# A change to a kernel

A Trainium2 kernel in raw Bass. Each change is traced through the code before it is run; then its result is given, and at the end why.

## The inputs

From the reference program:

~~~python
D_MODEL = 1024
BATCH = 1
SEQ = 512
DEPTH = 2
N_A_LAYERS = DEPTH // 2
N_B_LAYERS = DEPTH - N_A_LAYERS
A_HEADS = 8
A_HEAD_DIM = D_MODEL // A_HEADS
MOBA_BLOCK = 256
MOBA_TOPK = 3
MOBA_Q_CHUNK = 64
B_HEADS = 8
QK_NOPE_DIM = 128
QK_ROPE_DIM = 64
V_HEAD_DIM = D_MODEL // B_HEADS
Q_LORA_RANK = D_MODEL // 2
KV_LORA_RANK = D_MODEL // 4
MLA_Q_BLOCK = 128
D_FF = ((8 * D_MODEL // 3 + 255) // 256) * 256
ROPE_THETA = 10000.0
NORM_EPS = 1e-6
N_SUBLAYER_NORMS = 6
kernel_name = "yoco_moba_mla_macaron_sandwich"
_drawn_inputs = setup_inputs
def setup_inputs(seed: int = 0) -> dict:
    key = jax.random.key(seed)
    ks = jax.random.split(key, 20)
    def w(k, shape, fan_in):
        return jax.random.normal(k, shape, jnp.float32) * fan_in ** -0.5
    def gain(k, shape):
        return 1.0 + 0.02 * jax.random.normal(k, shape, jnp.float32)
    return {
        'x': jax.random.normal(ks[0], (BATCH, SEQ, D_MODEL), jnp.float32),
        'norm_gains': gain(ks[1], (DEPTH, N_SUBLAYER_NORMS, D_MODEL)),
        'ffn_w1': w(ks[2], (DEPTH, 2, D_MODEL, D_FF), D_MODEL),
        'ffn_w3': w(ks[3], (DEPTH, 2, D_MODEL, D_FF), D_MODEL),
        'ffn_w2': w(ks[4], (DEPTH, 2, D_FF, D_MODEL), D_FF),
        'moba_w_qkv': w(ks[5], (N_A_LAYERS, D_MODEL, 3 * A_HEADS * A_HEAD_DIM), D_MODEL),
        'moba_w_o': w(ks[6], (N_A_LAYERS, A_HEADS * A_HEAD_DIM, D_MODEL), A_HEADS * A_HEAD_DIM),
        'mla_w_dq': w(ks[7], (N_B_LAYERS, D_MODEL, Q_LORA_RANK), D_MODEL),
        'mla_q_norm': gain(ks[8], (N_B_LAYERS, Q_LORA_RANK)),
        'mla_w_uq': w(ks[9], (N_B_LAYERS, Q_LORA_RANK, B_HEADS * (QK_NOPE_DIM + QK_ROPE_DIM)), Q_LORA_RANK),
        'mla_w_o': w(ks[10], (N_B_LAYERS, B_HEADS * V_HEAD_DIM, D_MODEL), B_HEADS * V_HEAD_DIM),
        'kv_in_norm': gain(ks[11], (D_MODEL,)),
        'w_dkv_kr': w(ks[12], (D_MODEL, KV_LORA_RANK + QK_ROPE_DIM), D_MODEL),
        'kv_norm': gain(ks[13], (KV_LORA_RANK,)),
        'w_ukv': w(ks[14], (KV_LORA_RANK, B_HEADS * (QK_NOPE_DIM + V_HEAD_DIM)), KV_LORA_RANK),
    }
def setup_inputs(seed=0):
    import zlib
    import numpy as np
    out = dict(_drawn_inputs(seed))
    spreads = {}
    factors = {'mla_q_norm': 8.0, 'kv_in_norm': 5.434, 'kv_norm': 5.03}
    for name, (base, spread) in spreads.items():
        noise = np.random.default_rng([zlib.crc32(name.encode()), seed]).standard_normal(out[name].shape)
        drawn = base * np.exp(spread * noise) if base else spread * noise
        out[name] = jnp.asarray(drawn.astype(out[name].dtype))
    for name, factor in factors.items():
        out[name] = (out[name] * factor).astype(out[name].dtype)
    return out
~~~

## The kernel

This version passes the check below. Parts that the changes do not touch are left out, as marked.

~~~python
from contextlib import ExitStack
import concourse.bass as bass
from concourse import mybir
ALU = mybir.AluOpType
ACT = mybir.ActivationFunctionType
F32 = mybir.dt.float32
F32R = mybir.dt.float32r
AX_X = mybir.AxisListType.X
P = 128
SLOTS = 4
UT = 8
NEG = -3.0e38
def yoco_kernel(nc: bass.Bass, x, norm_gains, ffn_w1, ffn_w3, ffn_w2, moba_w_qkv, moba_w_o, mla_w_dq,
                mla_q_norm, mla_w_uq, mla_w_o, kv_in_norm, w_dkv_kr, kv_norm, w_ukv,
                rope_a, rope_r, out):
    _, S, D = x.shape
    L, _, _, FF = ffn_w1.shape
    KD = D // P
    KF = FF // P
    TS = S // P
    HEADS = moba_w_o.shape[1] // P
    QR = mla_w_dq.shape[2]
    KQ = QR // P
# ... lines 24 to 34 left out
    FS, KH = 6, KD // 2
# ... lines 36 to 48 left out
    U0 = [sum(len(s) for s in stages[:i]) for i in range(len(stages))]
    R0 = [sum(results[:i]) for i in range(len(stages))]
# ... lines 51 to 57 left out
    for st in FFN_STAGE:
# ... lines 59 to 65 left out
    (N_PRE0, N_F0, N_PRE1, N_MOBA, N_PRE2, N_F1, N_PRE3, N_CKV, N_F2, N_PRE4, N_CQ, N_MLA, N_PRE5, N_F3) = range(14)
    POST_FFN, POST_WO = (N_F0, N_F1, N_F2, N_F3), (N_MOBA, N_MLA)
    TAIL = [TAIL_FFN if n in POST_FFN else TAIL_WO if n in POST_WO else () for n in range(14)]
    LAST = [len(tail) for tail in TAIL]
# ... lines 70 to 76 left out
    EV0 = [sum(2 if i in POST_FFN + POST_WO else 1 for i in range(n)) for n in range(15)]
    RT0 = [EV0[n] - (n > N_PRE4) for n in range(14)]
# ... lines 79 to 82 left out
    HT = TS // 2
    def half(e):
        return slice(e * HALF, (e + 1) * HALF)
    SQ_SCALE = [D ** -0.5] * 14
    SQ_SCALE[N_CKV] = SQ_SCALE[N_CQ] = KVR ** -0.5
    assert D == 32 * 32 and KVR == 16 * 16 and QR == 2 * KVR
    X_LOAD, X_F0, X_MOBA, X_F1, X_F2, X_MLA, X_F3 = range(7)
    GROUPS, OUT_GROUPS = ((0, 2), (2, 5), (5, KD)), tuple((k, k + 2) for k in range(0, KD, 2))
    X0 = [0] + [KD // 2 + 2 * len(GROUPS) * i for i in range(6)]
    XG0 = [2 * KD * i + (KD if i > 3 else 0) for i in range(6)]
# ... lines 93 to 98 left out
    with ExitStack() as ctx:
# ... lines 100 to 113 left out
        xg = sb("xg", [P, 2, KD, S], F32R)
        y = at("y", [P, KD, S], F32, xg_base + 4 * KD * S)
        raw = sb("raw", [P, SLOTS, UT, P])
        wh = sb("wh", [P, SLOTS, UT, P], F32R)
        wl = sb("wl", [P, SLOTS, UT, P], F32R)
# ... lines 119 to 123 left out
        Rb = sb("Rb", [P, S])
        sumsq = sb("sumsq", [P, S])
        usum = at("usum", [P, 4, HALF], F32, rb_at)
        T = [sb(f"tmp{i}", [P, S]) for i in range(4)]
# ... lines 128 to 130 left out
        ident = sb("ident", [P, P])
# ... lines 132 to 135 left out
        rtok = sb("rtok", [P, TS])
# ... lines 137 to 162 left out
        cosR = over("cosR", [P, S])
        sinR = over("sinR", [P, S])
# ... lines 165 to 179 left out
        oT = over("oT", [P, 2, HEADS, S], F32R)
# ... lines 181 to 183 left out
        rope_q = (T[1], T[0], T[2])
        rope_k = tuple(at(f"rope_k{i}", [P, S], F32, o)
# ... lines 186 to 188 left out
        BANK = [(0, 2 * P), (0, 0), (1, 0), (2, 0)]
        PIECES = [(0,), (1,), (2, 3)]
        acc = [ctx.enter_context(nc.psum_tensor(f"acc{i}", [P, S], F32)) for i in range(4)]
        duo = [ctx.enter_context(nc.psum_tensor(f"duo{i}", [P, 2 * S], F32)) for i in range(2)]
        aux, *sco = [duo[i][:, o:o + S] for i in range(2) for o in (0, S)]
        norm_bank = (aux, sco[0])
        piece_bank = (acc[2], acc[3], acc[2])
        x_bank = (*sco, aux)
        xt_bank, yt_bank = acc, (sco[1], sco[2], aux, acc[0])
        def square_buf(n, i):
# ... lines 199 to 206 stand in the diff
            return ((acc[2], acc[3], acc[0], acc[1]), (sco[1], sco[2], acc[2], acc[3]))[e]
# ... lines 208 to 214 stand in the diff
        wo_bank = (acc[0], acc[1], sco[1], sco[2])
        def sem(name):
            return ctx.enter_context(nc.semaphore(name))
        raw_full = [sem(f"raw_full{i}") for i in range(SLOTS)]
# ... lines 219 to 226 left out
        w_lo = sem("w_lo")
        unit_done = sem("unit_done")
        head_psum = sem("head_psum")
        half_psum = sem("half_psum")
        evacuated = sem("evacuated")
# ... lines 232 to 240 left out
        xg_ready = sem("xg_ready")
# ... lines 242 to 247 left out
        rtok_ready = sem("rtok_ready")
        r_psum = sem("r_psum")
        r_ready = sem("r_ready")
# ... lines 251 to 267 left out
        mask_ready = sem("mask_ready")
        table_ready = sem("table_ready")
        swapped = sem("swapped")
        roped = sem("roped")
        part_hi = sem("part_hi")
        part_lo = sem("part_lo")
        vT_psum = sem("vT_psum")
        v_hi = sem("v_hi")
        v_lo = sem("v_lo")
        score_psum = sem("score_psum")
        softmax_step = sem("softmax_step")
        nmx_ready = sem("nmx_ready")
        exp_ready = sem("exp_ready")
        prob_ready = sem("prob_ready")
# ... lines 282 to 286 left out
        o_lo = sem("o_lo")
# ... lines 288 to 294 left out
        def f32(ap):
            return ap.bitcast(F32)
# ... lines 297 to 306 left out
        def tile_banks(j):
            return acc[j], duo[j][:].rearrange("p (a s) -> p a s", s=HALF)
        def x_quarters():
            return ((slice(0, KH), half(0)), (slice(KH, KH + 2), half(0)), (slice(KH + 2, KD), half(0)),
                    (slice(KH, KD), half(1)))
        def out_part(i):
# ... lines 313 to 319 stand in the diff
            return lambda k: (cqT[:, 0, k], cqT[:, 1, k])
        mla_rr = {("k", 0): KQ, ("r", 0): KQ + 1, ("v", 0): KQ + 2, ("q", 0): KQ + 3}
        for h in range(1, HEADS):
            for a in ("r",) * (h % 2 == 0) + ("q", "k", "v"):
                mla_rr[a, h // 2 if a == "r" else h] = KQ + len(mla_rr)
# ... lines 325 to 336 left out
        def _(sp):
            def slot_free(u):
                if isinstance(u, int) and u < SLOTS:
                    return
                sp.wait_ge(w_lo, u - SLOTS + 1)
# ... lines 342 to 387 left out
            def plain(u0, w, cols):
                for n, c in enumerate(cols):
                    slot_free(u0 + n)
                    load((u0 + n) % SLOTS, 0, w[:, :, c:c + P])
            def shared_kv():
                dkv = kpn(w_dkv_kr)
                plain(KV_U0, dkv, range(0, KVR, P))
                for part in range(2):
                    u = KV_U0 + KK + part
                    slot_free(u)
                    sp.dma_start(raw[:, u % SLOTS, 0:UT // 2, 0:ROPE],
                                 dkv[:, part * UT // 2:(part + 1) * UT // 2, KVR:KVR + ROPE]
                                 ).then_inc(raw_full[u % SLOTS], 16)
            def load_x(e):
                for c in range(HT * e, HT * (e + 1)):
# ... lines 403 to 409 stand in the diff
            plain(U0[5], kpn(mla_w_dq[0]), range(0, QR, P))
            uq, ukv = kpn(mla_w_uq[0]), kpn(w_ukv)
            u = U0[5] + KQ
            for g in range(HEADS // 2):
                slot_free(u)
                for c, src in rope_columns(HQ * 2 * g + P, HQ * (2 * g + 1) + P):
                    sp.dma_start(raw[:, u % SLOTS, 0:KQ, c:c + ROPE], uq[:, :, src:src + ROPE]
                                 ).then_inc(raw_full[u % SLOTS], 16)
# ... lines 418 to 431 left out
            for i in range(4):
                sp.wait_ge(copied_dve, i + 1)
                c, cols = out_part(i)
# ... lines 435 to 482 left out
        def _(act):
            s = nc.scalar
            COPY, SQUARE, EXP, SILU = ACT.Copy, ACT.Square, ACT.Exp, ACT.Silu
            def load_table(function):
                s.activation(warm, neghalf[:, 0:2], function)
# ... lines 488 to 492 left out
            def split(u):
                if u < NU:
                    split_hi(u % SLOTS, units[u][0], u, landed[u])
# ... lines 496 to 509 left out
            def tail_square(n, u_end, e, i):
# ... lines 511 to 515 left out
                s.activation(last_square(n, i)[:, half(e)], tail_banks(n, e)[i][:, half(e)], SQUARE,
                             scale=SQ_SCALE[n]).then_inc(sq_last, 1)
            def tail_y(n, e, i, g_post):
                y_tile(TAIL[n][i], tail_banks(n, e)[i], g_post, half(e))
            def x_hi(t, e, m, groups, gcol):
                group = [k for k, (a, b) in enumerate(groups) if a <= m < b][0]
                act.wait_ge(x_ready, X0[t] + len(groups) * e + group + 1)
                s.activation(xg[:, 0, m, half(e)], xT[:, m, half(e)], COPY,
                             scale=gains[:, gcol + m:gcol + m + 1]).then_inc(xhi_ready, 1)
            def x_squares(t, n, e):
# ... lines 526 to 528 left out
                for k in range(0, KD, KD // 2):
                    s.activation(sqs[:, k:k + KD // 2, half(e)], xT[:, k:k + KD // 2, half(e)], SQUARE,
                                 scale=SQ_SCALE[n]).then_inc(sq_ready, 1)
            def x_update(t, n, g_post, u, gcol, n_pre):
                last = LAST[n] - 1
# ... lines 534 to 557 left out
            def ffn(st, n_post, g_pre, g_post, kv=None):
# ... lines 559 to 609 left out
                def x_part(i):
                    ks, cols = x_quarters()[i]
# ... lines 612 to 680 left out
            def exchange(products, count, bufs=rope_q):
                act.wait_ge(products, count)
                for i, o in ((P // 2, 0), (0, P // 2)):
                    s.activation(bufs[2][o:o + P // 2], bufs[0][i:i + P // 2], COPY).then_inc(swapped, 1)
# ... lines 685 to 689 left out
            def softmax_exp(n):
                act.wait_ge(nmx_ready, n + 1)
                if n > 1:
                    act.wait_ge(probT_psum, 3 * (n - 1))
                for c in range(TS):
                    bank, o = BANK[c]
                    s.activation(prob_of(n, c), sco[bank][:, o:o + (c + 1) * P], EXP,
                                 bias=nmx[:, c:c + 1], scale=A_SCALE if n < HEADS else qscale[:, c:c + 1],
                                 accum_out=psums[:, c:c + 1]).then_inc(exp_ready, 1)
            def probT_split(n, pieces):
                for b in pieces:
                    act.wait_ge(probT_psum, 3 * n + b + 1)
                    for src, at_ in piece_parts(b):
                        ins = s.activation(probT[:, 0, at_], src, COPY)
                    ins.then_inc(probT_hi, 1)
            def probT_zeros():
                s.activation(probT[:, :, TOFF[TS - 1] - P:TOFF[TS - 1]],
                             ident[:].unsqueeze(1).broadcast_to([P, 2, P]), COPY, scale=0.0)
            def o_split(n):
# ... lines 709 to 716 stand in the diff
                    if m:
                        split(u + m + SLOTS)
                    else:
                        v = u + SLOTS
                        act.wait_ge(raw_full[v % SLOTS], landed[v])
                        act.wait_ge(unit_done, u + 1)
                        for k, signal in ((0, wo_hi), (KH, w_hi)):
                            s.activation(wh[:, v % SLOTS, k:k + KH], raw[:, v % SLOTS, k:k + KH], COPY
                                         ).then_inc(signal, 1)
                    act.wait_ge(unit_done, u + m + 1)
                    square(n, m, wo_bank[m][:])
                    y_tile(m, wo_bank[m], g_post)
# ... lines 729 to 738 left out
            for e in range(2):
# ... lines 740 to 745 left out
                for m in range(KD):
# ... lines 747 to 754 left out
                    s.activation(xg[:, 0, m, half(e)], xT[:, m, half(e)], COPY,
                                 scale=gains[:, m:m + 1]).then_inc(xhi_ready, 1)
# ... lines 757 to 761 left out
                x_squares(X_LOAD, N_PRE0, e)
            split(4)
            split(5)
# ... lines 765 to 815 stand in the diff
            s.dma_start(sinT[:], rope_r[1]).then_inc(table_in, 16)
            out_proj(u + 3 * HEADS, N_MOBA, gain(0, 3, 0))
            x_update(X_MOBA, N_MOBA, gain(0, 3, 0), U0[2], gain(0, 4, 0), N_PRE2)
            split(U0[2] + 4)
# ... lines 820 to 828 left out
            for w in (KV_U0 + KK, KV_U0 + KK + 1):
                act.wait_ge(raw_full[w % SLOTS], landed[w])
                act.wait_ge(unit_done, w - SLOTS + 1)
# ... lines 832 to 866 left out
            def exchanged(gg, i):
                act.wait_ge(evacuated, r + mla_rr["r", gg] + 1)
                exchange_head(ROPE * i)
            def rotated(gg, i):
                act.wait_ge(roped, 2 * HEADS + 2 + gg)
                part(qrT[ROPE * i:ROPE * (i + 1), i], T[3][ROPE * i:ROPE * (i + 1)])
# ... lines 873 to 936 left out
            for i in range(4):
                act.wait_ge(x_psum, KD + KD // 2 + i + 1)
                c, cols = out_part(i)
                s.activation(xout[:, 1, c, cols], xt_bank[i][:], COPY).then_inc(copied_act, 1)
        @block.vector
        def _(dve):
# ... lines 943 to 947 left out
            def split(u):
                if u < NU:
                    split_lo(u % SLOTS, units[u][0], u)
# ... lines 951 to 983 left out
            def x_group(t, n, e, group, groups, r_end):
# ... lines 985 to 994 left out
                last = group == len(groups) - 1
# ... lines 996 to 1052 left out
            def ffn(st, n_post, kv=None):
# ... lines 1054 to 1067 left out
                def plain(f):
                    scaled(f, 0)
                    scaled(f, 1)
                    plain_gated(f)
# ... lines 1072 to 1132 left out
                def tile_lo(w, i, slot):
                    dve.wait_ge(w_hi, w + i + 1)
                    if i == 2:
                        cols = slice(2 * UT, 3 * UT + KH)
# ... lines 1137 to 1150 left out
                def x_part(i):
                    ks, cols = x_quarters()[i]
# ... lines 1153 to 1175 left out
                def fast(f, j, dst, counts):
                    w, g, banks, slot = tile_unit(u, f), G0 + f - FS, tile_banks(j), 2 * (1 - j)
# ... lines 1178 to 1219 left out
            def rope_products(u_count, bank, cos, sin, bufs=rope_q):
                dve.wait_ge(unit_done, u_count)
                v.tensor_tensor(bufs[0][:], bank, sin[:], ALU.mult)
                v.tensor_tensor(bufs[1][:], bank, cos[:], ALU.mult).then_inc(evacuated, 1)
# ... lines 1224 to 1231 left out
            def softmax_mask(n):
                dve.wait_ge(score_psum, 3 * (n + 1))
                if n % HEADS == 0:
                    dve.wait_ge(mask_ready, 2 * (n // HEADS + 1))
                for c in range(TS):
                    bank, o = BANK[c]
                    diag = sco[bank][:, o + c * P:o + (c + 1) * P]
                    ins = v.tensor_tensor(diag, diag, mask[:], ALU.add)
                step(ins)
            def softmax_max(n, scale=None, among=None):
                for c in range(TS):
                    if among is not None and c == TS - 1:
                        among()
                    bank, o = BANK[c]
                    ins = v.tensor_reduce(mx[:, c:c + 1], sco[bank][:, o:o + (c + 1) * P], AX_X, ALU.max)
                step(ins)
                if scale is not None:
                    scale()
                if n < HEADS:
                    v.tensor_scalar(nmx[:], mx[:], -A_SCALE, None, ALU.mult).then_inc(nmx_ready, 1)
                else:
                    v.scalar_tensor_tensor(out=nmx[:], in0=mx[:], scalar=-1.0, in1=qscale[:],
                                           op0=ALU.mult, op1=ALU.mult).then_inc(nmx_ready, 1)
            def softmax_norm(n):
                dve.wait_ge(exp_ready, TS * (n + 1))
                step(v.reciprocal(rsums[:], psums[:]))
                for c in range(TS):
                    pc = prob_of(n, c)
                    v.tensor_scalar(pc, pc, rsums[:, c:c + 1], None, ALU.mult).then_inc(prob_ready, 1)
            def probT_split(n, pieces):
                for b in pieces:
                    dve.wait_ge(probT_hi, 3 * n + b + 1)
                    for src, at_ in piece_parts(b):
                        ins = v.tensor_tensor(probT[:, 1, at_], src, f32(probT[:, 0, at_]), ALU.subtract)
                    ins.then_inc(probT_lo, 1)
            def o_split(n):
# ... lines 1268 to 1276 stand in the diff
                    if m:
                        split(u + m + SLOTS)
                        add_square(n, m)
                    else:
                        w, nth = u + SLOTS, POST_WO.index(n)
                        for k, high, count, signal in ((0, wo_hi, nth + 1, wo_lo), (KH, w_hi, w + 1, w_lo)):
                            dve.wait_ge(high, count)
                            v.tensor_tensor(wl[:, w % SLOTS, k:k + KH], raw[:, w % SLOTS, k:k + KH],
                                            f32(wh[:, w % SLOTS, k:k + KH]), ALU.subtract).then_inc(signal, 1)
# ... lines 1286 to 1311 left out
            v.tensor_scalar(halves, halves, 0.5, None, ALU.mult).then_inc(gains_ready, 1)
# ... lines 1313 to 1316 left out
            u, r = U0[1], R0[1]
            pre_norm(N_PRE1, u)
            norm_factor(N_PRE1)
            dve.wait_ge(table_in, 32)
# ... lines 1321 to 1378 stand in the diff
            x_update(X_MOBA, N_MOBA, gain(0, 4, 0), U0[2], R0[2])
            pre_norm(N_PRE2, U0[2])
            norm_factor(N_PRE2)
# ... lines 1382 to 1388 left out
            for w in (KV_U0 + KK, KV_U0 + KK + 1):
                dve.wait_ge(w_hi, w + 1)
                v.tensor_tensor(wh[:, w % SLOTS, 0:UT // 2, ROPE:2 * ROPE], raw[:, w % SLOTS, 0:UT // 2, 0:ROPE],
                                f32(wh[:, w % SLOTS, 0:UT // 2, 0:ROPE]), ALU.subtract).then_inc(w_lo, 1)
            def kv_results():
                split(KV_U0 + 4)
                split(KV_U0 + 5)
                for m in range(KK):
                    dve.wait_ge(unit_done, KV_U0 + m + 1)
# ... lines 1398 to 1454 left out
            def products(gg):
                rope_products(mla_unit(gg) + 1, att_banks[5][mla_rr["r", gg]][:], cosT, sinT)
            def rotated(i):
                rows, beside = slice(ROPE * i, ROPE * (i + 1)), slice(ROPE * (1 - i), ROPE * (2 - i))
                dve.wait_ge(part_hi, parts[0] + 1)
                v.tensor_tensor(qrT[beside, i], T[3][rows], f32(qrT[rows, i]), ALU.subtract).then_inc(part_lo, 1)
                parts[0] += 1
# ... lines 1462 to 1542 left out
            for i in range(4):
                dve.wait_ge(yt_psum, i + 1)
                dve.wait_ge(copied_act, KD // 2 + i + 1)
                c, cols = out_part(i)
# ... lines 1547 to 1549 left out
        def _(pe):
# ... lines 1551 to 1563 left out
            def from_x(buf, cols=slice(0, S)):
                return lambda k: (buf[:, 0, k, cols], buf[:, 1, k, cols])
            def mean(n, e=0, cols=range(TS), parts=None):
                pe.wait_ge(sumsq_added, A0[n + 1] - (LAST[n] - 1 if LAST[n] and e == 0 else 0))
                if LAST[n]:
                    pe.wait_ge(sq_last, SQ_LAST0[n] + LAST[n] * (e + 1))
                if EV0[n]:
                    pe.wait_ge(r_ready, EV0[n])
                if parts is None:
                    parts = [sumsq[:] if n in (N_CKV, N_CQ) else sqs[:, 0]]
                o = 0
                for c in cols:
                    for src in parts:
                        ins = t.transpose(norm_bank[e][:, o:o + P], src[:, c * P:(c + 1) * P], ident[:])
                        o += P
                ins.then_inc(var_psum, 1)
            def spread(n, e=0, cols=range(TS)):
                pe.wait_ge(rtok_ready, RT0[n] + e + 1)
                for c in cols:
                    ins = t.transpose(norm_bank[e][:, c * P:(c + 1) * P], rtok[:, c:c + 1].broadcast_to([P, P]),
                                      ident[:])
                ins.then_inc(r_psum, 1)
            def post_mean(n, e):
                mean(n, e, range(HT * e, HT * (e + 1)), [sumsq[:], last_square(n, LAST[n] - 1)[:]])
            def post_spread(n, e):
                spread(n, e, range(HT * e, HT * (e + 1)))
            def unit(u, dst, moving, n=UT, **kw):
                pe.wait_ge(w_lo, u + 1)
                tiles(dst, u % SLOTS, 0, n, moving, **kw).then_inc(unit_done, 1)
            def pair(u, banks, buf, xg0, cols, done, streamed, after=None):
                pe.wait_ge(*((w_lo, u + 2) if u else (first_lo, 2)))
                for k in range(UT):
                    if u == 0 and k == KH:
                        pe.wait_ge(w_lo, 2)
                    if streamed:
                        pe.wait_ge(xg_ready, xg0 + k + 1)
                    for a in range(2):
                        ins = product(banks[a][:, cols], wh[:, (u + a) % SLOTS, k], wl[:, (u + a) % SLOTS, k],
                                      buf[:, 0, k, cols], buf[:, 1, k, cols], k == 0, k == UT - 1)
                        if k == UT - 1 and done:
# ... lines 1604 to 1609 stand in the diff
                    def after(k):
                        first = e == 0
                        if first and n_post is not None and (p, k) == (0, 1):
                            post_mean(n_post, 1)
# ... lines 1614 to 1620 left out
                for e in range(2):
                    for p in range(2):
                        if e == 0 and n_post is not None:
                            pe.wait_ge(evacuated, r - (LAST[n_post] if p == 0 else 0))
# ... lines 1625 to 1647 left out
            def ffn(st, xg0, n_last, n_pre, n_post, between=None):
# ... lines 1649 to 1727 left out
                for s in range(ND - 1):
                    down(a, s, banks[0][0], half(0))
                    down(a, s, banks[1][0], half(1)).then_inc(unit_done, 1)
                down(a, ND - 1, banks[0][0], half(0)).then_inc(half_psum, 1)
                pe.wait_ge(evacuated, r0 + b - 3)
# ... lines 1733 to 1735 left out
                down(a, ND - 1, banks[1][0], half(1),
                     before=lambda k: post_mean(n_post, 0) if k == 3 else None).then_inc(unit_done, 1)
                for s in range(ND):
# ... lines 1739 to 1743 left out
                    down(b, s, banks[1][1], half(1), before=first_norm).then_inc(unit_done, 1)
            def att_dst(st, rr):
                if att_free[st][rr]:
                    pe.wait_ge(evacuated, R0[st] + att_free[st][rr])
                return att_banks[st][rr][:]
# ... lines 1749 to 1757 stand in the diff
                    ins = product(dst, qh[:, 0, c * P:(c + 1) * P], qh[:, 1, c * P:(c + 1) * P],
                                  kh[:, 0, 0:w], kh[:, 1, 0:w], True, rope is None)
                    if rope is not None:
                        q_rows = qrT[:, rope, c * P:(c + 1) * P]
                        t.matmul(dst, q_rows, key_hi[:, 0:w], start=False, stop=False)
                        ins = t.matmul(dst, q_rows, key_lo[rope][:, 0:w], start=False, stop=True)
                    if c:
# ... lines 1765 to 1773 stand in the diff
                    for j in PIECES[b]:
                        for c in range(j, TS):
                            ins = t.transpose(piece_bank[b][:, o:o + P], prob_of(n, c, j), ident[:])
                            o += P
                    ins.then_inc(probT_psum, 1)
# ... lines 1779 to 1787 stand in the diff
                        pe.wait_ge(probT_lo, 3 * n + j + 1)
                    w = max(TS - j, 2) * P
                    end = TOFF[j] + (TS - j) * P
                    ins = product(aux[:, S - w:S], v_h[:, j], v_l[:, j], probT[:, 0, end - w:end],
                                  probT[:, 1, end - w:end], j == 0, j == TS - 1)
                ins.then_inc(pv_psum, 1)
# ... lines 1794 to 1801 stand in the diff
                last = heads + HEADS - 1
                def heads_out(cols=slice(0, S)):
                    return lambda k: (o_of(heads + k, 0)[:, cols], o_of(heads + k, 1)[:, cols])
                def heads_done(m, first, end):
                    if first == 0:
# ... lines 1807 to 1825 stand in the diff
                heads_done(3, 0, HEADS - 2)
                prob_transposes(last, (2,))
                values(last)
                for m in range(4):
                    heads_done(m, HEADS - 2, HEADS - 1)
                pe.wait_ge(o_lo, last + 1)
                for m in range(4):
                    heads_done(m, HEADS - 1, HEADS).then_inc(unit_done, 1)
                for i, m in enumerate(TAIL_WO):
                    if i > 1:
                        pe.wait_ge(evacuated, att + i - 1)
                    if i:
                        pe.wait_ge(w_lo, u + m + 1)
                    else:
                        pe.wait_ge(wo_lo, POST_WO.index(n) + 1)
                    def rest_of_unit(k, i=i, m=m):
                        if (i, k) == (0, KH):
                            pe.wait_ge(w_lo, u + m + 1)
                    tiles(tail_banks(n, 0)[i][:, half(0)], (u + m) % SLOTS, 0, UT, heads_out(half(0)),
                          before=rest_of_unit).then_inc(half_psum, 1)
                for i, m in enumerate(TAIL_WO):
# ... lines 1847 to 1851 left out
                    pe.wait_ge(evacuated, att + i + 3)
                    unit(u + m, tail_banks(n, 1)[i][:, half(1)], heads_out(half(1)), before=first_norm)
            pe.wait_ge(const_ready, 3)
            def x_transposes(e):
                for c in range(HT * e, HT * (e + 1)):
                    pe.wait_ge(x_in[c], 16)
                for q in range(KD // 2):
# ... lines 1859 to 1865 left out
                    if e == 0 and q == 0:
                        pe.wait_ge(gains_in, 64)
                        t.transpose(acc[3][:, 0:NG], gin[0:NG, :], ident[0:NG, 0:NG]).then_inc(gains_psum, 1)
# ... lines 1869 to 1898 stand in the diff
            quad(5, XG0[X_F2], N_F2, N_PRE4)
            def head_part(a, h, before=None):
                first, n = {"q": (0, KQ), "k": (KQ, KK), "v": (KQ + KK, KK)}[a]
                w = mla_unit(h // 2, h)
                pe.wait_ge(w_lo, w + 1)
# ... lines 1904 to 1906 left out
            head_part("k", 0).then_inc(head_psum, 1)
            unit(mla_unit(0), att_dst(5, mla_rr["r", 0]), q_of(0), KQ,
                 before=lambda k: pe.wait_ge(evacuated, r + k + 1))
            head_part("v", 0).then_inc(head_psum, 1)
            head_part("q", 0).then_inc(unit_done, 1)
            value_transposes(HEADS, r + mla_rr["v", 0] + 1)
            head_part("q", 1).then_inc(head_psum, 1)
            def mla_scores(h):
                pe.wait_ge(evacuated, r + max(mla_rr["q", h], mla_rr["k", h]) + 1)
# ... lines 1916 to 1982 left out
~~~

## The check

Each version is built for the chip and then run in the instruction-level simulator with its race detector on. The run must end, and the outputs must be finite and agree with the reference within bounds. A version can fail by a data race, a semaphore race, a deadlock, NaN or inf, wrong values, a read of memory that it has not written, or a refusal by the build. The simulator fills memory that was never written with NaN and refuses most reads of bytes that still belong to an earlier tile.

## Change 1, to the kernel above

~~~diff
--- before.py
+++ after.py
@@ -199,8 +199,8 @@
             if n == N_CQ:
                 return (cosR, sinR, prob[:, 0:S])[i - 1]
             return T[0] if n in POST_FFN else T[(i - 1) % 3]
-        def vT_bank(n):
-            return acc[3] if n else aux
+        VG = HEADS // 2
+        V_UNITS, V_RES = 2 * KD // 2, 2 * TS
         def tail_banks(n, e):
             if n in POST_FFN:
                 return ((acc[2], acc[3]), (sco[1], sco[2]))[e]
@@ -208,7 +208,7 @@
         def last_square(n, i):
             return (T[1], T[2], T[0], Rb)[i]
         att_banks, att_free = {}, {}
-        for st, special in ((1, {4: sco[2], 5: acc[0], 6: aux}), (5, {KQ: sco[1], KQ + 1: sco[2]})):
+        for st, special in ((1, dict(enumerate((*acc, *sco, aux, *acc)))), (5, {KQ: sco[1], KQ + 1: sco[2]})):
             att_banks[st] = [special.get(rr, acc[rr if rr < 4 else rr % 2]) for rr in range(results[st] - WO_R)]
             att_free[st] = [max([i + 1 for i in range(rr) if att_banks[st][i] is b], default=0)
                             for rr, b in enumerate(att_banks[st])]
@@ -313,7 +313,12 @@
             c, d = divmod(i, 2)
             return c, slice(D // 2 * d, D // 2 * (d + 1))
         def values_of(n):
+            if n < HEADS:
+                return tuple(oT[:, a, n].rearrange("p (t d) -> p t d", d=P) for a in range(2))
             return vh[:, n % 2, 0], vh[:, n % 2, 1]
+        def values_part(i, a):
+            g, c = divmod(i, TS)
+            return oT[:, a, VG * g:VG * (g + 1), c * P:(c + 1) * P]
         def o_of(n, a):
             return oT[:, a, n] if n < HEADS else oM[a][:, n - HEADS]
         def q_of(_):
@@ -403,7 +408,13 @@
                     sp.dma_start(xin[:, c], x[0, c * P:(c + 1) * P]).then_inc(x_in[c], 16)
             ffn(0, 0, 0)
             qkv = kpn(moba_w_qkv[0])
-            plain(U0[1], qkv, [HEADS * P * a + P * h for h in range(HEADS) for a in range(3)])
+            for i in range(V_UNITS):
+                g, j = divmod(i, KD // 2)
+                slot_free(U0[1] + i)
+                sp.dma_start(raw[:, i % SLOTS].rearrange("p (k h) n -> p k (h n)", k=2),
+                             qkv[:, 2 * j:2 * j + 2, (2 * HEADS + VG * g) * P:(2 * HEADS + VG * (g + 1)) * P]
+                             ).then_inc(raw_full[i % SLOTS], 16)
+            plain(U0[1] + V_UNITS, qkv, [HEADS * P * a + P * h for h in range(HEADS) for a in range(2)])
             plain(U0[1] + 3 * HEADS, kpn(moba_w_o[0]), range(0, D, P))
             ffn(2, 0, 1)
             ffn(4, 1, 0)
@@ -709,8 +720,8 @@
                 act.wait_ge(pv_psum, n + 1)
                 s.activation(o_of(n, 0), aux[:], COPY).then_inc(o_hi, 1)
             def v_split(n):
-                act.wait_ge(vT_psum, n + 1)
-                s.activation(values_of(n)[0], vT_bank(n)[:].rearrange("p (t d) -> p t d", d=P), COPY
+                act.wait_ge(vT_psum, n - HEADS + 1)
+                s.activation(values_of(n)[0], acc[3][:].rearrange("p (t d) -> p t d", d=P), COPY
                              ).then_inc(v_hi, 1)
             def out_proj(u, n, g_post):
                 for m in range(TAIL_WO[0]):
@@ -765,51 +776,53 @@
             ffn(0, N_F0, gain(0, 0, 0), gain(0, 1, 0))
             u, r = U0[1], R0[1]
             x_update(X_F0, N_F0, gain(0, 1, 0), u, gain(0, 2, 0), N_PRE1)
-            split(u + 4)
-            split(u + 5)
-            load_table(EXP)
-            split(u + 6)
-            split(u + 7)
+            def values_hi(i):
+                act.wait_ge(head_psum, i + 1)
+                act.wait_ge(rtok_ready, RT0[N_PRE1] + 1)
+                c = i % TS
+                s.activation(values_part(i, 0), att_banks[1][i][:].rearrange("p (h d) -> p h d", d=P), COPY,
+                             scale=rtok[:, c:c + 1]).then_inc(v_hi, 1)
             def exchanged(h, i):
-                exchange(evacuated, r + 3 * h + i + 1, (rope_q, rope_k)[i])
+                exchange(evacuated, r + V_RES + 2 * h + i + 1, (rope_q, rope_k)[i])
             def rotated(h, i):
                 act.wait_ge(roped, 2 * h + i + 1)
                 if h:
                     act.wait_ge(score_psum, 3 * h)
                 part((qh, kh)[i][:, 0], (rope_q, rope_k)[i][1][:])
+            split(u + 4)
+            split(u + 5)
+            load_table(EXP)
+            for i in range(TS):
+                values_hi(i)
+            for w in range(6, 11):
+                split(u + w)
             probT_zeros()
+            for i in range(TS, 2 * TS):
+                values_hi(i)
+            split(u + 11)
             for i in range(2):
                 exchanged(0, i)
             for i in range(2):
                 rotated(0, i)
-            v_split(0)
             for i in range(2):
+                split(u + 12 + i)
                 exchanged(1, i)
-            for i in range(2):
-                rotated(1, i)
-            softmax_exp(0)
-            v_split(1)
-            split(u + 8)
-            split(u + 9)
-            for h in range(1, HEADS - 1):
-                exchanged(h + 1, 0)
-                probT_split(h - 1, (0, 1))
-                rotated(h + 1, 0)
-                split(u + 3 * h + 7)
-                if h == 1:
+            for h in range(HEADS):
+                if h:
+                    probT_split(h - 1, (0, 1))
+                if h + 1 < HEADS:
+                    for i in range(2):
+                        rotated(h + 1, i)
+                softmax_exp(h)
+                if h:
                     probT_split(h - 1, (2,))
-                softmax_exp(h)
-                exchanged(h + 1, 1)
-                if h > 1:
-                    probT_split(h - 1, (2,))
-                split(u + 3 * h + 8)
-                rotated(h + 1, 1)
-                o_split(h - 1)
-                split(u + 3 * h + 9)
-                v_split(h + 1)
-            probT_split(HEADS - 2, (0, 1, 2))
-            softmax_exp(HEADS - 1)
-            o_split(HEADS - 2)
+                for i in range(2):
+                    if h + 2 < HEADS:
+                        exchanged(h + 2, i)
+                    if i and h:
+                        o_split(h - 1)
+                    if h + 1 < HEADS:
+                        split(u + 14 + 2 * h + i)
             probT_split(HEADS - 1, (0, 1, 2))
             o_split(HEADS - 1)
             s.dma_start(cosT[:], rope_r[0]).then_inc(table_in, 16)
@@ -1268,9 +1281,9 @@
                 dve.wait_ge(o_hi, n + 1)
                 v.tensor_tensor(o_of(n, 1), aux[:], f32(o_of(n, 0)), ALU.subtract).then_inc(o_lo, 1)
             def v_split(n):
-                dve.wait_ge(v_hi, n + 1)
+                dve.wait_ge(v_hi, V_RES + n - HEADS + 1)
                 v_h, v_l = values_of(n)
-                v.tensor_tensor(v_l, vT_bank(n)[:].rearrange("p (t d) -> p t d", d=P), f32(v_h),
+                v.tensor_tensor(v_l, acc[3][:].rearrange("p (t d) -> p t d", d=P), f32(v_h),
                                 ALU.subtract).then_inc(v_lo, 1)
             def out_proj(u, n):
                 for m in range(TAIL_WO[0]):
@@ -1321,58 +1334,51 @@
             v.tensor_tensor(cosR[:], cosT[:], Rb[:], ALU.mult).then_inc(table_ready, 1)
             v.tensor_tensor(sinR[:], sinT[:], Rb[:], ALU.mult).then_inc(table_ready, 1)
             dve.wait_ge(table_ready, 2)
-            def evac_v(u_count, bank):
-                dve.wait_ge(unit_done, u_count)
-                v.tensor_tensor(T[3][:], bank, Rb[:], ALU.mult).then_inc(evacuated, 1)
+            def values_lo(i):
+                dve.wait_ge(v_hi, i + 1)
+                c = i % TS
+                v.scalar_tensor_tensor(out=values_part(i, 1), in0=att_banks[1][i][:].rearrange("p (h d) -> p h d", d=P),
+                                       scalar=rtok[:, c:c + 1], in1=f32(values_part(i, 0)), op0=ALU.mult, op1=ALU.subtract
+                                       ).then_inc(evacuated, 1)
             def products(h, i):
                 if h:
                     dve.wait_ge(part_lo, 2 * (h - 1) + i + 1)
-                rope_products(u + 3 * h + i + 1, att_banks[1][3 * h + i][:], cosR, sinR, (rope_q, rope_k)[i])
+                rope_products(u + V_UNITS + 2 * h + i + 1, att_banks[1][V_RES + 2 * h + i][:], cosR, sinR,
+                              (rope_q, rope_k)[i])
             def rotated(h, i):
                 part(2 * h + i, (qh, kh)[i], (rope_q, rope_k)[i][1])
-            products(0, 0)
-            products(0, 1)
-            split(u + 6)
-            evac_v(u + 3, acc[2][:])
-            rotated(0, 0)
-            rotated(0, 1)
-            products(1, 0)
-            products(1, 1)
-            split(u + 7)
-            v_split(0)
-            softmax_mask(0)
-            softmax_max(0)
-            evac_v(u + 6, att_banks[1][5][:])
-            rotated(1, 0)
-            rotated(1, 1)
-            softmax_norm(0)
-            v_split(1)
-            split(u + 8)
-            split(u + 9)
-            for h in range(1, HEADS - 1):
-                products(h + 1, 0)
+            for i in range(TS):
+                values_lo(i)
+            for w in range(6, 11):
+                split(u + w)
+            for i in range(TS, 2 * TS):
+                values_lo(i)
+            split(u + 11)
+            for i in range(2):
+                products(0, i)
+            for i in range(2):
+                rotated(0, i)
+            for i in range(2):
+                split(u + 12 + i)
+                products(1, i)
+            for h in range(HEADS):
                 softmax_mask(h)
-                probT_split(h - 1, (0, 1))
+                if h:
+                    probT_split(h - 1, (0, 1))
                 softmax_max(h)
-                rotated(h + 1, 0)
-                split(u + 3 * h + 7)
-                if h == 1:
+                if h + 1 < HEADS:
+                    for i in range(2):
+                        rotated(h + 1, i)
+                softmax_norm(h)
+                if h:
                     probT_split(h - 1, (2,))
-                softmax_norm(h)
-                products(h + 1, 1)
-                if h > 1:
-                    probT_split(h - 1, (2,))
-                split(u + 3 * h + 8)
-                rotated(h + 1, 1)
-                o_split(h - 1)
-                split(u + 3 * h + 9)
-                evac_v(u + 3 * h + 6, att_banks[1][3 * h + 5][:])
-                v_split(h + 1)
-            probT_split(HEADS - 2, (0, 1, 2))
-            softmax_mask(HEADS - 1)
-            softmax_max(HEADS - 1)
-            softmax_norm(HEADS - 1)
-            o_split(HEADS - 2)
+                for i in range(2):
+                    if h + 2 < HEADS:
+                        products(h + 2, i)
+                    if i and h:
+                        o_split(h - 1)
+                    if h + 1 < HEADS:
+                        split(u + 14 + 2 * h + i)
             probT_split(HEADS - 1, (0, 1, 2))
             o_split(HEADS - 1)
             out_proj(u + 3 * HEADS, N_MOBA)
@@ -1604,6 +1610,45 @@
                             ins.then_inc(unit_done, 1)
                     if after is not None:
                         after(k)
+            def values_product(dst, slot, k, c, start, stop):
+                (x_h, x_l), cols = from_x(xg, slice(c * P, (c + 1) * P))(k), slice(VG * (k % 2), VG * (k % 2 + 1))
+                dst = dst[:].rearrange("p (h d) -> p h d", d=P)
+                t.matmul(dst, x_h, wh[:, slot, cols], start=start, stop=False)
+                t.matmul(dst, x_h, wl[:, slot, cols], start=False, stop=False)
+                return t.matmul(dst, x_l, wh[:, slot, cols], start=False, stop=stop)
+            def all_values(xg0, n_post, n_pre):
+                u, r = U0[1], R0[1]
+                pe.wait_ge(evacuated, r - LAST[n_post])
+                for e in range(2):
+                    for k in range(KD):
+                        if e == 0:
+                            pe.wait_ge(w_lo, u + k // 2 + 1)
+                        pe.wait_ge(xg_ready, xg0 + KD * e + k + 1)
+                        for c in range(HT * e, HT * (e + 1)):
+                            ins = values_product(att_banks[1][c], k // 2, k, c, k == 0, k == KD - 1)
+                            if k == KD - 1:
+                                ins.then_inc(head_psum, 1)
+                        if e and k % 2:
+                            ins.then_inc(unit_done, 1)
+                        if (e, k) == (0, 0):
+                            post_mean(n_post, 1)
+                        if (e, k) == (0, 3):
+                            post_spread(n_post, 1)
+                        if (e, k) == (1, 4):
+                            mean(n_pre)
+                        if (e, k) == (1, 7):
+                            spread(n_pre)
+                for k in range(KD):
+                    w = u + KD // 2 + k // 2
+                    pe.wait_ge(w_lo, w + 1)
+                    for c in range(TS):
+                        if k == 0 and c == TS - 1:
+                            pe.wait_ge(r_ready, EV0[n_pre] + 1)
+                        ins = values_product(att_banks[1][TS + c], w % SLOTS, k, c, k == 0, k == KD - 1)
+                        if k == KD - 1:
+                            ins.then_inc(head_psum, 1)
+                    if k % 2:
+                        ins.then_inc(unit_done, 1)
             def quad(st, xg0, n_post, n_pre, between=None):
                 u, r = U0[st], R0[st]
                 def among(p, e):
@@ -1749,9 +1794,9 @@
             def scores(n, rope=None):
                 if n:
                     pe.wait_ge(exp_ready, TS * n)
+                else:
+                    pe.wait_ge(evacuated, R0[1] + V_RES)
                 for c in range(TS):
-                    if n == 0 and c == TS - 1:
-                        pe.wait_ge(evacuated, R0[1] + 5)
                     bank, o = BANK[c]
                     w = max(c + 1, 2) * P
                     dst = sco[bank][:, o:o + w]
@@ -1765,9 +1810,11 @@
                         ins.then_inc(score_psum, 1)
             def prob_transposes(n, pieces):
                 pe.wait_ge(prob_ready, TS * (n + 1))
+                if n == 0:
+                    pe.wait_ge(evacuated, R0[1] + V_RES + TS)
                 for b in pieces:
-                    if b == 1 and (n + 1) % HEADS:
-                        pe.wait_ge(v_lo, n + 2)
+                    if b == 1 and n >= HEADS and (n + 1) % HEADS:
+                        pe.wait_ge(v_lo, n - HEADS + 2)
                     if b == 2:
                         pe.wait_ge(probT_lo, 3 * n + 1)
                     o = 0
@@ -1779,9 +1826,10 @@
             def values(n):
                 if n:
                     pe.wait_ge(o_lo, n)
+                if n < HEADS:
+                    pe.wait_ge(evacuated, R0[1] + TS * (n // VG + 1))
                 else:
-                    pe.wait_ge(evacuated, R0[1] + 7)
-                pe.wait_ge(v_lo, n + 1)
+                    pe.wait_ge(v_lo, n - HEADS + 1)
                 v_h, v_l = values_of(n)
                 for j in range(TS):
                     if j < 3:
@@ -1794,8 +1842,8 @@
             def value_transposes(n, r_count):
                 pe.wait_ge(evacuated, r_count)
                 for j in range(TS):
-                    ins = t.transpose(vT_bank(n)[:, j * P:(j + 1) * P],
-                                      (T[3] if n < HEADS else Rb)[:, j * P:(j + 1) * P], ident[:])
+                    ins = t.transpose(acc[3][:, j * P:(j + 1) * P],
+                                      Rb[:, j * P:(j + 1) * P], ident[:])
                 ins.then_inc(vT_psum, 1)
             def out_proj(st, u, r, n, heads, last_scores):
                 att = R0[st] + r
@@ -1807,19 +1855,41 @@
                         pe.wait_ge(w_lo, u + m + 1)
                     return tiles(wo_bank[m][:], (u + m) % SLOTS, 0, end, heads_out(), start=first == 0,
                                  stop=end == HEADS, k0=first)
-                pe.wait_ge(evacuated, att - 1)
-                pe.wait_ge(o_lo, last - 2)
-                heads_done(0, 0, HEADS - 3)
-                value_transposes(last, att)
-                prob_transposes(last - 1, (0,))
-                last_scores()
-                prob_transposes(last - 1, (1,))
-                pe.wait_ge(o_lo, last - 1)
-                heads_done(0, HEADS - 3, HEADS - 2)
-                prob_transposes(last - 1, (2,))
-                pe.wait_ge(evacuated, att)
-                heads_done(1, 0, HEADS - 2)
-                values(last - 1)
+                def mla_heads():
+                    pe.wait_ge(evacuated, att - 1)
+                    pe.wait_ge(o_lo, last - 2)
+                    heads_done(0, 0, HEADS - 3)
+                    value_transposes(last, att)
+                    prob_transposes(last - 1, (0,))
+                    last_scores()
+                    prob_transposes(last - 1, (1,))
+                    pe.wait_ge(o_lo, last - 1)
+                    heads_done(0, HEADS - 3, HEADS - 2)
+                    prob_transposes(last - 1, (2,))
+                    pe.wait_ge(evacuated, att)
+                    heads_done(1, 0, HEADS - 2)
+                    values(last - 1)
+                def moba_heads():
+                    last_scores(last - 1)
+                    prob_transposes(last - 2, (0, 1))
+                    pe.wait_ge(evacuated, att - 1)
+                    pe.wait_ge(o_lo, last - 3)
+                    heads_done(0, 0, HEADS - 4)
+                    prob_transposes(last - 2, (2,))
+                    values(last - 2)
+                    pe.wait_ge(evacuated, att)
+                    heads_done(1, 0, HEADS - 4)
+                    last_scores(last)
+                    prob_transposes(last - 1, (0, 1))
+                    pe.wait_ge(o_lo, last - 1)
+                    heads_done(0, HEADS - 4, HEADS - 2)
+                    prob_transposes(last - 1, (2,))
+                    values(last - 1)
+                    heads_done(1, HEADS - 4, HEADS - 2)
+                if st == 1:
+                    moba_heads()
+                else:
+                    mla_heads()
                 pe.wait_ge(exp_ready, TS * (last + 1))
                 heads_done(2, 0, HEADS - 2)
                 prob_transposes(last, (0, 1))
@@ -1869,30 +1939,26 @@
             x_transposes(0)
             ffn(0, XG0[X_LOAD], None, N_PRE0, N_F0, between=lambda: x_transposes(1))
             u, r = U0[1], R0[1]
-            quad(1, XG0[X_F0], N_F0, N_PRE1)
-            def qkv_unit(rr):
-                unit(u + rr, att_dst(1, rr), from_x(xg))
-            qkv_unit(4)
-            qkv_unit(5)
-            value_transposes(0, r + 3)
+            all_values(XG0[X_F0], N_F0, N_PRE1)
+            def qk_unit(h, i):
+                rr = V_RES + 2 * h + i
+                unit(u + V_UNITS + 2 * h + i, att_dst(1, rr), from_x(xg))
             def moba_scores(h):
                 pe.wait_ge(part_lo, 2 * (h + 1))
                 scores(h)
-            for h in range(HEADS - 1):
+            for h in range(2):
+                qk_unit(h, 0)
+                qk_unit(h, 1)
+            for h in range(HEADS - 2):
                 moba_scores(h)
                 if h:
                     prob_transposes(h - 1, (0, 1))
-                    qkv_unit(3 * h + 4)
+                qk_unit(h + 2, 0)
+                if h:
                     prob_transposes(h - 1, (2,))
-                    qkv_unit(3 * h + 5)
                     values(h - 1)
-                if h + 2 < HEADS:
-                    if h == 0:
-                        pe.wait_ge(v_lo, 1)
-                    qkv_unit(3 * h + 6)
-                if h + 2 < HEADS:
-                    value_transposes(h + 1, r + 3 * h + 6)
-            out_proj(1, u + 3 * HEADS, 3 * HEADS, N_MOBA, 0, lambda: moba_scores(HEADS - 1))
+                qk_unit(h + 2, 1)
+            out_proj(1, u + 3 * HEADS, 3 * HEADS, N_MOBA, 0, moba_scores)
             ffn(2, XG0[X_MOBA], N_MOBA, N_PRE2, N_F1)
             ffn(KV_ST, XG0[X_F1], N_F1, N_PRE3, N_F2)
             u, r = U0[5], R0[5]
~~~

### Trace

1. Hunks in order.
- `vT_bank` goes; `VG = 4`, `V_UNITS = 8` and `V_RES = 8` arrive.
- `att_banks[1]`: rr 0-3 are acc0-3, 4-6 sco0-2, 7 aux, 8-11 acc0-3, later ones acc0/acc1.
- `values_of(n)` for n < 8 is `oT[:, a, n]`; `values_part` is a [P, 4, 128] slice of oT.
- SP loads eight V units (two k rows by 512 columns), then 16 Q/K units.
- ACT and DVE: `v_split` offsets, new `values_hi`/`values_lo` on `head_psum`, `v_hi` and `evacuated`, and a new head loop.
- PE: `values_product`, `all_values`, waits in `scores`, `prob_transposes` and `values`, `moba_heads`, and the stage 1 schedule.

2. Units and results. 8 + 16 = 24 = `3 * HEADS`, so `U0` and `plain(U0[1] + 3 * HEADS, ...)` agree. Results are 8 + 16 = 24. DVE increments `evacuated` for `values_lo(0..7)`, then products (0,0), (0,1), (1,0) and so on, in rr order, which `att_free` needs. rr 8 waits for 1, rr 11 for 4, rr 12 for 9, rr 13 for 10.

3. Shapes. `raw[:, slot]` is [P, 8, 128], seen as [P, 2, 512]. The V columns start at (16 + 4g)·128. For k = 3 the slot is 1 and the tiles are 4:8. Each matmul has a [128, 128] stationary and 512 moving columns, one full bank. The result is [token, head·d], so `rtok[:, c]` per partition is the right factor. `values_part(5, a)` is heads 4-7, columns 128:256, which `v_h[:, j]` reads for j = 1.

4. Do the eight V groups clear each other's bits? Each owns a whole bank, with start at k = 0. c = 0 and 1 interleave in acc0 and acc1, so no group's start touches another.

5. Are the norm banks free? `post_mean(n_post, 1)` and its spread use sco0, and `mean(n_pre)` uses aux. Group 1 writes sco0 only after the e = 1 `xg_ready` waits, which follow the post-norm update. Aux, at i = 7, waits `r_ready, EV0[n_pre] + 1`. The exact readers are left out; the printed waits cover these banks.

6. Could slots deadlock? ACT's `split(u+4)` and `split(u+5)` need `unit_done` u+1 and u+2, given at e = 1, k = 1 and 3. `mean(n_pre)` follows k = 4. `values_hi(0..3)` needs four `head_psum` increments, at k = 7 of e = 0 and e = 1. `split(u+6)` needs u+3, `split(u+10)` needs u+7, reached at group 1's k = 5. `split(u+11)` needs u+8 and stands after `values_hi(7)`. At h = 6 the splits are 26 and 27, needing `unit_done` u+23 and u+24, both given by the last Q/K units. No cycle appears here.

7. Head loop, h = 0: `rotated(1, i)` on ACT waits `score_psum >= 3`, so qh/kh of head 0 are consumed. h = 3: PE does scores(3), the first two transpose pieces of head 2, Q(5), the last piece, values(2), K(5). DVE's `products(5, 0)` waits `part_lo >= 9`, given by `rotated(4, 0)` in the same trip. Last trips: `moba_heads` does scores(6), transposes(5), values(5), scores(7), transposes(6), values(6). `heads_done(0, 0, 4)` waits `o_lo >= 4`, matching heads 0-3.

8. Does probability transposition hit Q/K of head 1 in acc2/acc3? `prob_transposes(0)` waits `evacuated >= R0[1] + 12`, the count after `products(1, 1)`. Closed. `scores(0)` waits for 8 evacuations, so sco0-2 and aux are empty.

9. Does `o_split(n)` destroy values still needed? It writes `oT[:, :, n]` after `pv_psum >= n + 1`, and apart from `values_lo`, which `values(n)` waits for through `evacuated`, only `values(n)` reads that head's V. PV matmuls complete in program order by the Trainium skill's TensorE page, so the increment on the last one covers all. Closed.

10. Semaphores reused in stage 5. `vT_psum` loses eight increments, and its waits become `n - HEADS + 1`. `v_hi` gets eight in stage 1, and the MLA wait becomes `V_RES + n - HEADS + 1`. `v_lo` gets none in stage 1, and its waits become `n - HEADS + 1` and `+ 2`. These balance.

11. Does `head_psum` balance? `all_values` increments it at `k == KD - 1`: four times in the first group, four in the second, 8 in all. The printed old increments are in MLA: `head_part("k", 0).then_inc(head_psum, 1)`, v of head 0, q of head 1. `values_hi(i)` waits `head_psum, i + 1`, right only if the count was 0 before stage 1. In MLA, k of head 0 comes before any `unit_done` of its unit, so its evacuation was released by `head_psum`. Those wait lines are left out, but no hunk edits them, and the diff changes no name from before that a count could come from except `att_banks`/`att_free`, which carry bank choice and evacuation counts.

12. Numbers. If a MLA wait was right before with base b, it asks b + 1 for k of head 0. Now PE has made b + 8 increments before that product, so the wait passes at once. The same holds for v (b + 2) and q of head 1 (b + 3). If hidden increments had preceded stage 1, `values_hi(2)` would pass early instead. Both readings leave an unordered PSUM access.

13. Consequence. ACT or DVE reads the MLA k bank with nothing ordering it after `head_part("k", 0)`. The bank held earlier results, so it is written memory. All increments come from PE in order, so the increments do not race each other. Nothing is held back, so this is no hang. Wrong values would follow, but the unordered access to the bank is met first.

14. Forecast: stage 1 itself traces clean in numbering, banks and slots. The eight extra `head_psum` increments are uncompensated in the MLA stage, unlike `v_hi`, `v_lo` and `vT_psum`. The exact waits are unseen, which leaves some doubt. A data race on a PSUM bank between PE and the evacuating engine is expected.

Verdict before the run: it fails with a data race (chance of passing: 17 in 100).

### Result

The version was refused by the build.

~~~text
AssertionError: I-7990: 2 semaphore updates (head_psum, unit_done) on one instruction; bass accepts 1. The compiler would reject unit_done. Put unit_done on a later instruction.
  line 2046, in kernel: yoco_kernel(nc, *args)
  line 1555, in yoco_kernel: @block.tensor
  line 1942, in _: all_values(XG0[X_F0], N_F0, N_PRE1)
  line 1632, in all_values: ins.then_inc(unit_done, 1)
~~~

## Trying a fix

The message says that one instruction carries updates of `head_psum` and `unit_done`, where one is accepted. In `all_values` at `(e, k) == (1, 7)`, the matmul of `c == 3` gets `head_psum` inside the `c` loop; then `if e and k % 2` adds `unit_done`, its line 1632. The second group repeats this at `k == 7`. The change wrote both pairs. A repair must supply one completion signal serving slot reuse and bank evacuation. `unit_done` does: its increment on each group's last matmul makes the count `u + 4`, then `u + 8`, and the four banks are complete. Waiting for those counts removes all eight `head_psum` increments, including those that step 12 shows upsetting MLA's likely waits on that semaphore. Moving `unit_done` alone would leave that slip.

~~~diff
--- before.py
+++ after.py
@@ -778,5 +778,5 @@
             x_update(X_F0, N_F0, gain(0, 1, 0), u, gain(0, 2, 0), N_PRE1)
             def values_hi(i):
-                act.wait_ge(head_psum, i + 1)
+                act.wait_ge(unit_done, u + KD // 2 * (i // TS + 1))
                 act.wait_ge(rtok_ready, RT0[N_PRE1] + 1)
                 c = i % TS
@@ -1627,6 +1627,4 @@
                         for c in range(HT * e, HT * (e + 1)):
                             ins = values_product(att_banks[1][c], k // 2, k, c, k == 0, k == KD - 1)
-                            if k == KD - 1:
-                                ins.then_inc(head_psum, 1)
                         if e and k % 2:
                             ins.then_inc(unit_done, 1)
@@ -1646,6 +1644,4 @@
                             pe.wait_ge(r_ready, EV0[n_pre] + 1)
                         ins = values_product(att_banks[1][TS + c], w % SLOTS, k, c, k == 0, k == KD - 1)
-                        if k == KD - 1:
-                            ins.then_inc(head_psum, 1)
                     if k % 2:
                         ins.then_inc(unit_done, 1)
~~~

Every V matmul now carries at most one update, and MLA's `head_psum` counts return to their old base. The later wait adds no cycle: `values_hi(0)` needs `unit_done` at `u + 4`, reached with slots already split, and `values_hi(4)` needs `u + 8`, whose last split `u + 7` stands before it. The remaining risk is a fault hidden by the build refusal, such as the early writes to `oT` over memory still in use, whose placement is left out. Chance of passing: 66 in 100.

The patched version passed the check.

The patched version passed the simulator check and was not run on a chip. One signal for slot reuse and bank evacuation was a choice and not a need: the message itself offers to put `unit_done` on a later instruction. The patch cures the double update and adds more order than before: `values_hi` of c = 0, 1 and 2 now waits for the group's last matmul at c = 3. The MLA reading rests on left-out waits, and no run tested it alone. No other printed instruction takes two updates.

## Why change 1 failed

The deciding rule comes from the build: bass accepts one semaphore update on a matmul. Before the change, the last product of `pair` carried `unit_done` only, and `head_psum` sat on separate `head_part` products, so no printed instruction took both. Because the tensor engine's products complete in order, `unit_done` on a group's last matmul also vouches for all the banks that the group filled before it.

On a chip. The build refuses this version, so no program exists and nothing reaches a chip.

The trace in hindsight. Step 11 quoted the `k == KD - 1` increments and counted eight correctly, but did not ask which other update the same `ins` receives. Step 6 had placed the `unit_done` increments at odd k and the `head_psum` increments at k = 7, but did not see that two of them meet on one matmul. Step 14 then called stage 1 clean in numbering, banks and slots without testing each instruction.

The race of steps 12 to 14 was a different suspicion: eight extra `head_psum` counts before the MLA stage. The build refused the version that has those counts, so the race was never run. The patched version does not have it, because the value products now signal only `unit_done`.

To carry over. When a change adds several conditional `then_inc` calls on a variable that outlives its loop, run the trip where all the conditions hold and count the updates on that one instruction, since the build message allows one. Count signals per instruction as well as per semaphore.
